# Slot accounting in the software planner for the two phase-B buffers that stay live across a plan flush

A Trainium2 kernel in Tile, reviewed for correctness before it was run.

## The reference

~~~python
import math
import jax, jax.numpy as jnp
from jax import lax
import numpy as np
D_MODEL = 1024
BATCH = 1
SEQ = 1024
DEPTH = 1
DEC_BATCH = 1
DEC_SEQ = 4096
PAST_LEN = 128
HEAD_DIM = 64
N_HEADS = 8
KV_HEADS = 2
GROUP = N_HEADS // KV_HEADS
D_ATTN = N_HEADS * HEAD_DIM
D_KV = KV_HEADS * HEAD_DIM
D_CONV = D_MODEL // 2
CONV_GROUPS = 8
D_MIX = D_ATTN + D_CONV
WINDOW = 128
BLOCK = 128
KEY_SPAN = BLOCK + 2 * WINDOW
CONV_K = 31
CONV_PAD = (CONV_K - 1) // 2
PROJ_WIDTH = D_ATTN + 2 * D_KV + D_ATTN + 2 * D_CONV + D_CONV
SPLITS = (D_ATTN, D_ATTN + D_KV, D_ATTN + 2 * D_KV, 2 * D_ATTN + 2 * D_KV,
          2 * D_ATTN + 2 * D_KV + 2 * D_CONV)
EPS = 1e-6
NEG = -1e30
kernel_name = "hymba_swa_conformer_encoder"
def rms_norm(x, g):
    xf = x.astype(jnp.float32)
    y = xf * lax.rsqrt(jnp.mean(xf * xf, axis=-1, keepdims=True) + EPS)
    return (y * g.astype(jnp.float32)).astype(x.dtype)
def layer_norm(x, g, b):
    xf = x.astype(jnp.float32)
    mu = jnp.mean(xf, axis=-1, keepdims=True)
    var = jnp.mean(jnp.square(xf - mu), axis=-1, keepdims=True)
    y = (xf - mu) * lax.rsqrt(var + EPS)
    return (y * g.astype(jnp.float32) + b.astype(jnp.float32)).astype(x.dtype)
def alibi_slopes(n):
    return jnp.asarray([2.0 ** (-8.0 * (h + 1) / n) for h in range(n)], dtype=jnp.float32)
def windowed_gqa(q, k, v, sink):
    B, L, H, Dh = q.shape
    nblk = L // BLOCK
    qb = q.reshape(B, nblk, BLOCK, KV_HEADS, GROUP, Dh)
    kp = jnp.pad(k, ((0, 0), (WINDOW, WINDOW), (0, 0), (0, 0)))
    vp = jnp.pad(v, ((0, 0), (WINDOW, WINDOW), (0, 0), (0, 0)))
    scale = 1.0 / math.sqrt(Dh)
    slopes = alibi_slopes(N_HEADS).reshape(KV_HEADS, GROUP)[:, :, None, None]
    sk = sink.astype(jnp.float32).reshape(KV_HEADS, GROUP)[:, :, None, None]
    qi_idx = jnp.arange(BLOCK)[:, None]
    kj_idx = jnp.arange(KEY_SPAN)[None, :]
    dist = qi_idx - kj_idx + WINDOW
    adist = jnp.abs(dist)
    bias = -slopes * adist.astype(jnp.float32)
    def one_block(i):
        qi = lax.dynamic_index_in_dim(qb, i, axis=1, keepdims=False)
        ki = lax.dynamic_slice_in_dim(kp, i * BLOCK, KEY_SPAN, axis=1)
        vi = lax.dynamic_slice_in_dim(vp, i * BLOCK, KEY_SPAN, axis=1)
        s = jnp.einsum('bqkgd,bskd->bkgqs', qi, ki,
                       preferred_element_type=jnp.float32) * scale + bias
        key_pos = i * BLOCK - WINDOW + kj_idx
        valid = (adist <= WINDOW) & (key_pos >= 0) & (key_pos < L)
        s = jnp.where(valid, s, NEG)
        m = jnp.maximum(jnp.max(s, axis=-1, keepdims=True), sk)
        p = jnp.exp(s - m)
        denom = jnp.sum(p, axis=-1, keepdims=True) + jnp.exp(sk - m)
        w = (p / denom).astype(v.dtype)
        return jnp.einsum('bkgqs,bskd->bqkgd', w, vi)
    out = lax.map(one_block, jnp.arange(nblk))
    return jnp.transpose(out, (1, 0, 2, 3, 4, 5)).reshape(B, L, H * Dh)
def conformer_conv(u, dw_w, dw_b, ln_g, ln_b):
    val, gate = jnp.split(u, 2, axis=-1)
    h = val * jax.nn.sigmoid(gate)
    h = lax.conv_general_dilated(h, dw_w[:, None, :], window_strides=(1,),
                                 padding=[(CONV_PAD, CONV_PAD)],
                                 dimension_numbers=('NWC', 'WIO', 'NWC'),
                                 feature_group_count=D_CONV) + dw_b
    h = layer_norm(h, ln_g, ln_b)
    return jax.nn.silu(h)
def hybrid_layer(x, norm_g, w_in, sink, dw_w, dw_b, ln_g, ln_b, w_out):
    B, L, _ = x.shape
    h = rms_norm(x, norm_g)
    proj = h @ w_in
    q, k, v, g_attn, u_conv, g_conv = jnp.split(proj, SPLITS, axis=-1)
    q = q.reshape(B, L, N_HEADS, HEAD_DIM)
    k = k.reshape(B, L, KV_HEADS, HEAD_DIM)
    v = v.reshape(B, L, KV_HEADS, HEAD_DIM)
    attn = windowed_gqa(q, k, v, sink)
    conv = conformer_conv(u_conv, dw_w, dw_b, ln_g, ln_b)
    mix = jnp.concatenate([attn * jax.nn.silu(g_attn),
                           conv * jax.nn.silu(g_conv)], axis=-1)
    return x + mix @ w_out
def trunk(x, norm_g, w_in, attn_sink, dw_w, dw_b, conv_ln_g, conv_ln_b, w_out, final_g):
    for l in range(DEPTH):
        x = hybrid_layer(x, norm_g[l], w_in[l], attn_sink[l], dw_w[l], dw_b[l],
                         conv_ln_g[l], conv_ln_b[l], w_out[l])
    return rms_norm(x, final_g)
def setup_inputs(seed: int = 0) -> dict:
    key = jax.random.key(seed)
    ks = jax.random.split(key, 12)
    f32 = jnp.float32
    x_prompt = jax.random.normal(ks[0], (BATCH, SEQ, D_MODEL), f32)
    x_sample = jax.random.normal(ks[1], (DEC_BATCH, DEC_SEQ, D_MODEL), f32)
    norm_g = 1.0 + 0.02 * jax.random.normal(ks[2], (DEPTH, D_MODEL), f32)
    w_in = jax.random.normal(ks[3], (DEPTH, D_MODEL, PROJ_WIDTH), f32) * D_MODEL ** -0.5
    attn_sink = 0.5 * jax.random.normal(ks[4], (DEPTH, N_HEADS), f32)
    dw_w = jax.random.normal(ks[5], (DEPTH, CONV_K, D_CONV), f32) * CONV_K ** -0.5
    dw_b = 0.02 * jax.random.normal(ks[6], (DEPTH, D_CONV), f32)
    conv_ln_g = 1.0 + 0.02 * jax.random.normal(ks[7], (DEPTH, D_CONV), f32)
    conv_ln_b = 0.02 * jax.random.normal(ks[8], (DEPTH, D_CONV), f32)
    w_out = jax.random.normal(ks[9], (DEPTH, D_MIX, D_MODEL), f32) * D_MIX ** -0.5
    final_g = 1.0 + 0.02 * jax.random.normal(ks[10], (D_MODEL,), f32)
    return {"x_prompt": x_prompt, "x_sample": x_sample, "norm_g": norm_g, "w_in": w_in,
            "attn_sink": attn_sink, "dw_w": dw_w, "dw_b": dw_b, "conv_ln_g": conv_ln_g,
            "conv_ln_b": conv_ln_b, "w_out": w_out, "final_g": final_g}
def reference(x_prompt, x_sample, norm_g, w_in, attn_sink, dw_w, dw_b, conv_ln_g, conv_ln_b,
              w_out, final_g):
    y_prompt = trunk(x_prompt, norm_g, w_in, attn_sink, dw_w, dw_b, conv_ln_g, conv_ln_b,
                     w_out, final_g)
    y_sample = trunk(x_sample, norm_g, w_in, attn_sink, dw_w, dw_b, conv_ln_g, conv_ln_b,
                     w_out, final_g)
    return (y_prompt, y_sample)
_drawn_inputs = setup_inputs
def setup_inputs(seed=0):
    import zlib
    import numpy as np
    out = dict(_drawn_inputs(seed))
    spreads = {}
    factors = {'norm_g': 6.787,
     'attn_sink': 8.0,
     'dw_b': 18.662,
     'conv_ln_g': 34.932,
     'conv_ln_b': 35.617,
     'final_g': 8.497}
    for name, (base, spread) in spreads.items():
        noise = np.random.default_rng([zlib.crc32(name.encode()), seed]).standard_normal(out[name].shape)
        drawn = base * np.exp(spread * noise) if base else spread * noise
        out[name] = __import__('jax').numpy.asarray(drawn.astype(out[name].dtype))
    for name, factor in factors.items():
        out[name] = (out[name] * factor).astype(out[name].dtype)
    return out
~~~

## The kernel before

This version deadlocked:

~~~text
DeadlockException: Deadlock detected!
Tile x16B_6101_11844 (needed by I-11845, InstDMACopy from kernel.py::182) is waiting for a slot of tag 'x16B' of pool 'pxB' (bufs=1); all of that tag's slots are held by x16B_5662_11689.
If the tiles on a line above must be live at the same time, raise bufs= for their tag or give some of them another tag.
  line 712, in kernel: with tile.TileContext(nc) as tc:
~~~

~~~python
import math
from contextlib import ExitStack
import concourse.bass as bass
import concourse.tile as tile
from concourse import mybir
from concourse._compat import with_exitstack
from concourse.masks import make_identity
F16 = mybir.dt.float16
F32 = mybir.dt.float32
F32R = mybir.dt.float32r
I32 = mybir.dt.int32
AF = mybir.ActivationFunctionType
ALU = mybir.AluOpType
AX = mybir.AxisListType
P = 128
D = 1024
KD = D // P
H = 8
DH = 64
G = 512
NB = G // P
TAPS = 31
PAD = 15
HALO = P + PAD
HW = HALO + G + PAD
EPS = 1e-6
XSCALE = 2.0 ** 8
NT_A = 10
NT_B = 12
T_K, T_V, T_Q, T_G = 0, 1, 2, 6
INF = float("inf")
class Buf:
    def __init__(self, tag, make, t=None):
        self.tag, self.make, self.t = tag, make, t
        self.state, self.left, self.last, self.live = {}, 0, 0.0, make is None
class Op:
    __slots__ = ("eng", "cost", "fn", "prio", "seq", "ndep", "succ", "ready", "start", "end", "alloc", "bufs")
class Plan:
    LAT = {"PE": 0.0, "ACT": 90.0, "DVE": 70.0, "POOL": 60.0, "SP": 0.0}
    CROSS = 200.0
    NEAR = 60.0
    def __init__(self, tc):
        self.tc, self.ops, self.seq, self.shift = tc, [], 0, 0.0
        self.free = {e: 0.0 for e in self.LAT}
        self.dma = 0.0
        self.slots, self.queue = {}, {}
    def buf(self, pool, shape, dtype, tag, bufs):
        b = Buf(tag, True)
        n = self.seq
        b.make = lambda: pool.tile(shape, dtype, tag=tag, name=f"{tag}_{n}", bufs=bufs)
        if tag not in self.slots:
            self.slots[tag], self.queue[tag] = [0.0] * bufs, []
        return b
    def op(self, eng, cost, fn, r=(), w=()):
        o = Op()
        self.seq += 1
        o.eng, o.cost, o.fn, o.seq, o.prio = eng, cost, fn, self.seq, self.seq + self.shift
        o.succ, o.ready, o.end, o.start, o.alloc, o.bufs = [], 0.0, None, None, [], []
        deps = set()
        for items, write in ((r, False), (w, True)):
            for it in items:
                b, key = it if isinstance(it, tuple) else (it, None)
                if b.make and not b.state:
                    self.queue[b.tag].append(b)
                for k, (wr, rd) in b.state.items():
                    if key is None or k is None or k == key:
                        if wr is not None:
                            deps.add(wr)
                        if write:
                            deps.update(rd)
                if write:
                    if key is None:
                        b.state = {None: (o, [])}
                    else:
                        b.state[key] = (o, [])
                else:
                    b.state.setdefault(key, (None, []))[1].append(o)
                if b not in o.bufs:
                    o.bufs.append(b)
                    b.left += 1
        deps.discard(o)
        o.ndep = 0
        for d in deps:
            if d.end is None:
                d.succ.append(o)
                o.ndep += 1
            else:
                o.ready = max(o.ready, self._arrive(d, o))
        self.ops.append(o)
        return o
    def _arrive(self, d, o):
        return d.end + (self.LAT[d.eng] if d.eng == o.eng else self.CROSS)
    def _avail(self, o):
        t, taken = o.ready, {}
        for b in o.bufs:
            if b.live:
                continue
            s, n = self.slots[b.tag], taken.get(b.tag, 0)
            if len(s) <= n or self.queue[b.tag][n] is not b:
                return INF
            t = max(t, sorted(s)[n])
            taken[b.tag] = n + 1
        return t
    def flush(self):
        cand = {e: [o for o in self.ops if o.eng == e and o.ndep == 0] for e in self.free}
        left, order = len(self.ops), []
        while left:
            best = None
            for e, c in cand.items():
                f = self.free[e]
                for o in c:
                    s = max(f, self._avail(o))
                    if s == INF:
                        continue
                    k = (max(s, f + self.NEAR), o.prio)
                    if best is None or k[0] < best[0][0] or (k[0] == best[0][0] and e == best[2].eng and k[1] < best[0][1]):
                        best = (k, s, o)
            if best is None:
                raise RuntimeError(f"the plan has no instruction that can start: {[(e, o.seq, [b.tag for b in o.alloc]) for e, c in cand.items() for o in c][:20]}")
            _, s, o = best
            cand[o.eng].remove(o)
            left -= 1
            o.start = s
            if o.eng == "SP":
                self.free["SP"] = s + 60.0
                self.dma = max(self.dma, s + 1000.0) + o.cost
                o.end = self.dma + 1000.0
            else:
                self.free[o.eng] = o.end = s + o.cost
            for b in o.bufs:
                if not b.live:
                    b.live = True
                    o.alloc.append(b)
                    self.slots[b.tag].remove(min(self.slots[b.tag]))
                    self.queue[b.tag].pop(0)
            for b in o.bufs:
                b.left -= 1
                b.last = max(b.last, o.end)
                if b.left == 0 and b.tag in self.slots:
                    self.slots[b.tag].append(b.last + self.CROSS)
            for n in o.succ:
                n.ndep -= 1
                n.ready = max(n.ready, self._arrive(o, n))
                if n.ndep == 0:
                    cand[n.eng].append(n)
            order.append(o)
        with self.tc.manual_schedule():
            for o in sorted(order, key=lambda o: (o.start, o.seq)):
                for b in o.alloc:
                    b.t = b.make()
                o.fn()
        self.ops = []
def c_act(n, aps=0):
    return 50.0 + 0.834 * n + 93.0 * aps
def c_dve(n, aps=0):
    return 69.0 + n / 0.96 + 61.0 * aps
def c_dve2(n, aps=0):
    return 69.0 + n / 1.92 + 61.0 * aps
@with_exitstack
def hymba_kernel(ctx, tc, x_p, x_s, w_in, norm_g, sink, dw_w, vecs, w_out, final_g, dist, y_p, y_s):
    nc = tc.nc
    V, S, T, GP = nc.vector, nc.scalar, nc.tensor, nc.gpsimd
    PSUM = bass.MemoryType.PSUM
    pl = Plan(tc)
    seqs = [(x_p, y_p, x_p.shape[0]), (x_s, y_s, x_s.shape[0])]
    groups = []
    for si, (_, _, L) in enumerate(seqs):
        for g in range(L // G):
            groups.append((si, g, L // G))
    NG = len(groups)
    def pool(stack, name, side="left", space=None):
        kw = {} if space is None else {"space": space}
        return stack.enter_context(tc.tile_pool(name=name, bufs=1, side=side, reuse_waits="tile", **kw))
    cst = pool(ctx, "cst")
    dram = ctx.enter_context(tc.tile_pool(name="dram", bufs=1, space=bass.MemoryType.DRAM))
    psq = pool(ctx, "psq", space=PSUM)
    def perm(shape, dtype, name):
        return Buf(None, None, cst.tile(shape, dtype, name=name))
    def dbuf(shape, dtype, tag):
        return Buf(None, None, dram.tile(shape, dtype, tag=tag, name=tag))
    def dma(dst, src, nbytes, r, w):
        pl.op("SP", nbytes / 360.0, lambda: nc.sync.dma_start(dst(), src()), r=r, w=w)
    ident = cst.tile([P, P], F32, name="ident")
    make_identity(nc, ident)
    ones = cst.tile([1, P], F32, name="ones")
    V.memset(ones, 1.0)
    ng = perm([P, KD], F32, "ng")
    vec_b = perm([P, 3, 4], F32, "vec_sb")
    taps_b = perm([P, 4, TAPS], F32, "taps")
    ucol_b = perm([P, 22], F32, "ucol")
    ucolh_b = perm([P, 22], F32, "ucolh")
    qcol_b = perm([P, H], F32, "qcol")
    sink_b = perm([P, H], F32, "sink_sb")
    ucol, ucolh, qcol, vec_sb, taps, sink_sb = (b.t for b in (ucol_b, ucolh_b, qcol_b, vec_b, taps_b, sink_b))
    stA1, stA2, stB = ExitStack(), ExitStack(), ExitStack()
    wtsA = pool(stA1, "wtsA")
    stg = pool(stA1, "stg")
    pxA = pool(stA1, "pxA")
    smx = pool(stA1, "smx")
    pat = pool(stA2, "pat", side="right")
    psA = pool(stA2, "psA", side="right", space=PSUM)
    def small(pl_pool, n, tag, bufs=4, dt=F32, p=P):
        return pl.buf(pl_pool, [p, n], dt, tag, bufs)
    def rsqrt(sp, dst, v, eng, pre):
        en, cost = (V, 90.0) if eng == "DVE" else (GP, 270.0)
        yi = small(sp, 1, "rs_" + pre + "i", 2, I32)
        pl.op(eng, cost, lambda: en.tensor_scalar(yi.t, v.t.bitcast(I32), -0.5, 1597463007.0, ALU.mult, ALU.add), [v], [yi])
        cur, view = yi, (lambda b: b.t.bitcast(F32))
        for it in range(3):
            a, b = small(sp, 1, "rs_" + pre + "a", 2), small(sp, 1, "rs_" + pre + "b", 2)
            y = dst if it == 2 else small(sp, 1, "rs_" + pre + "y", 2)
            def step(cur=cur, view=view, a=a, b=b, y=y):
                pl.op(eng, cost + 80, lambda: en.tensor_scalar(a.t, view(cur), view(cur), v.t, ALU.mult, ALU.mult), [cur, v], [a])
                pl.op(eng, cost - 20, lambda: en.tensor_scalar(b.t, a.t, -0.5, 1.5, ALU.mult, ALU.add), [a], [b])
                pl.op(eng, cost, lambda: en.tensor_scalar(y.t, view(cur), b.t, None, ALU.mult), [cur, b], [y])
            step()
            cur, view = y, (lambda b: b.t)
    def weight(c, early):
        if early:
            w = pl.buf(pat, [P, KD, P], F32, ("pe", "sg")[c % 2], 2)
        else:
            w = pl.buf(stg, [P, KD, P], F32, "stage", 1)
        dma(lambda: w.t, lambda: w_in[c], 524288, [], [w])
        pl.op("POOL", 1900, lambda: GP.tensor_tensor(w.t, w.t, ng.t[:, :, None].to_broadcast([P, KD, P]), ALU.mult), [ng, w], [w])
        mx = small(smx, 1, "w_mx", 2)
        pl.op("DVE", 1140, lambda: V.tensor_reduce(mx.t, w.t, AX.XY, ALU.max, apply_absolute_value=True), [w], [mx])
        ptag = "s" if early else "pt"
        pt = pl.buf(psA, [P, 4, P], F32, ptag, 2)
        pl.op("PE", 110, lambda: T.transpose(pt.t[0:1, 0, :], mx.t, ident), [mx], [pt])
        m1, e2 = small(smx, 1, "w_m1", 2, p=1), small(smx, 2, "w_e2", 2, p=1)
        pl.op("DVE", 210, lambda: V.tensor_reduce(m1.t, pt.t[0:1, 0, :], AX.X, ALU.max), [pt], [m1])
        pl.op("DVE", 75, lambda: V.tensor_scalar(m1.t, m1.t, 1e-30, None, ALU.max), [m1], [m1])
        pl.op("DVE", 75, lambda: V.tensor_scalar(e2.t[:, 0:1].bitcast(I32), m1.t.bitcast(I32), 0x7F800000, None, ALU.bitwise_and), [m1], [e2])
        pl.op("DVE", 75, lambda: V.tensor_scalar(e2.t[:, 1:2].bitcast(I32), e2.t[:, 0:1].bitcast(I32), 0x7F800000, None, ALU.bitwise_xor), [e2], [e2])
        pb = pl.buf(psA, [P, 4, P], F32, ptag, 2)
        pl.op("PE", 230, lambda: T.matmul(pb.t[:, 0, 0:2], ones, e2.t, start=True, stop=True), [e2], [pb])
        sg = small(smx, 1, "w_sg", 2)
        pl.op("DVE", 75, lambda: V.tensor_scalar(ucol[:, c : c + 1], pb.t[:, 0, 0:1], 2.0 ** -13 / XSCALE, None, ALU.mult), [pb], [(ucol_b, c)])
        pl.op("DVE", 75, lambda: V.tensor_scalar(ucolh[:, c : c + 1], pb.t[:, 0, 0:1], 2.0 ** -14 / XSCALE, None, ALU.mult), [pb], [(ucolh_b, c)])
        pl.op("DVE", 75, lambda: V.tensor_scalar(sg.t, pb.t[:, 0, 1:2], 2.0 ** 12, None, ALU.mult), [pb], [sg])
        if early:
            w16 = pl.buf(wtsA, [P, 2, KD, P], F16, f"wA{c}", 1)
            pl.op("ACT", c_act(1024, 1), lambda: S.activation(w16.t[:, 0], w.t, AF.Copy, scale=sg.t), [w, sg], [w16])
            pl.op("DVE", c_dve(1024, 1), lambda: V.scalar_tensor_tensor(w16.t[:, 1], w.t, sg.t, w16.t[:, 0], ALU.mult, ALU.subtract), [w, sg, w16], [w16])
            return w16
        w16 = pl.buf(stg, [P, 2, KD, P], F16, "split", 1)
        pl.op("ACT", c_act(1024, 1), lambda: S.activation(w.t, w.t, AF.Copy, scale=sg.t), [w, sg], [w])
        pl.op("ACT", c_act(1024), lambda: S.activation(w16.t[:, 0], w.t, AF.Copy), [w], [w16])
        pl.op("POOL", 1900, lambda: GP.tensor_tensor(w16.t[:, 1], w.t, w16.t[:, 0], ALU.subtract), [w, w16], [w16])
        wd = dbuf([P, 2 * KD * P], F16, f"wd{c}")
        dma(lambda: wd.t, lambda: w16.t.rearrange("p a k c -> p (a k c)"), 524288, [w16], [wd])
        return wd
    def split_wout(k):
        w = pl.buf(stg, [P, KD, P], F32, "stage", 1)
        wf = lambda: w.t.rearrange("p a b -> p (a b)")
        dma(wf, lambda: w_out[:, k, :], 524288, [], [w])
        if k < 4:
            pl.op("ACT", c_act(1024, 1), lambda: S.activation(wf(), wf(), AF.Copy, scale=ucolh[:, T_G + k : T_G + k + 1]), [w, (ucolh_b, T_G + k)], [w])
        hi = pl.buf(stg, [P, D], F32R, "split", 1)
        pl.op("ACT", c_act(1024), lambda: S.activation(hi.t, wf(), AF.Copy), [w], [hi])
        pl.op("POOL", 1900, lambda: GP.tensor_tensor(wf().bitcast(F32R), wf(), hi.t.bitcast(F32), ALU.subtract), [w, hi], [w])
        od = dbuf([P, 2, D], F32, f"od{k}")
        dma(lambda: od.t[:, 0], lambda: hi.t.bitcast(F32), 524288, [hi], [(od, 0)])
        dma(lambda: od.t[:, 1], wf, 524288, [w], [(od, 1)])
        return od
    def inproj(w16, x16):
        ps = pl.buf(psq, [P, G], F32, "mm", 2)
        for k in range(KD):
            def mm(k=k):
                for i, (a, b) in enumerate(((0, 0), (0, 1), (1, 0))):
                    T.matmul(ps.t, w16.t[:, a, k, :], x16.t[:, b, k, :], start=(k == 0 and i == 0), stop=(k == KD - 1 and i == 2))
            pl.op("PE", 648, mm, [w16, x16], [ps])
        return ps
    xscr, mscr = {}, {}
    dist_b = Buf(None, None, pat.tile([P, 3 * P], F32, name="dist_sb"))
    def new_x16(gi):
        return pl.buf(pxA, [P, 2, KD, G], F16, "x16", 2)
    def prep_x(gi, x16, b, eng="POOL", stag=None):
        si, g, _ = groups[gi]
        src = seqs[si][0]
        row = (g * NB + b) * P
        xb = pl.buf(pxA, [P, D], F32, "xb", 2) if stag is None else pl.buf(pat, [P, D], F32, stag, 2)
        dma(lambda: xb.t, lambda: src[row : row + P, :], 524288, [], [xb])
        sq = pl.buf(pxA, [P, D], F16, "sq", 1)
        ms, v, rs = small(smx, 1, "ms", 2), small(smx, 1, "msv", 2), small(smx, 1, "xrs", 2)
        pl.op("ACT", c_act(1024) + 100, lambda: S.activation(sq.t, xb.t, AF.Square, scale=1.0 / math.sqrt(D), accum_out=ms.t), [xb], [sq, ms])
        en = V if eng == "DVE" else GP
        pl.op(eng, 80 if eng == "DVE" else 250, lambda: en.tensor_scalar(v.t, ms.t, EPS, XSCALE ** -2, ALU.add, ALU.mult), [ms], [v])
        rsqrt(smx, rs, v, eng, "x")
        pl.op("ACT", c_act(1024, 1), lambda: S.activation(xb.t, xb.t, AF.Copy, scale=rs.t), [xb, rs], [xb])
        for hf in range(2):
            def half(hf=hf):
                pt = pl.buf(psA, [P, 4, P], F32, "pt", 2)
                def tr():
                    for k in range(4):
                        kk = hf * 4 + k
                        T.transpose(pt.t[:, k, :], xb.t[:, kk * P : (kk + 1) * P], ident)
                pl.op("PE", 440, tr, [xb], [pt])
                dst = lambda a: x16.t[:, a, hf * 4 : hf * 4 + 4, b * P : (b + 1) * P]
                pl.op("ACT", c_act(512), lambda: S.activation(dst(0), pt.t, AF.Copy), [pt], [(x16, (b, hf, 0))])
                pl.op("DVE", c_dve(512), lambda: V.tensor_tensor(dst(1), pt.t, dst(0), ALU.subtract), [pt, (x16, (b, hf, 0))], [(x16, (b, hf, 1))])
            half()
        if b == NB - 1:
            xd = dbuf([P, 2 * KD * G], F16, f"xd{gi}")
            dma(lambda: xd.t, lambda: x16.t.rearrange("p a k t -> p (a k t)"), 2097152, [x16], [xd])
            xscr[gi] = xd
    def new_group(gi):
        return {
            "k": pl.buf(pat, [P, 4, 2 * P + G], F32R, "kst", 2),
            "v": pl.buf(pat, [P, NB, 4, DH], F32R, "vst", 2),
            "q": pl.buf(pat, [P, H, G], F32R, "qst", 2),
            "sg": pl.buf(pat, [P, 4, G], F32, "sg", 2),
        }
    lo_half, hi_half = slice(0, 64), slice(64, 128)
    def group_proj(gi, x16, own, prev, t):
        si, g, _ = groups[gi]
        kst, vst, qst, sg = own["k"], own["v"], own["q"], own["sg"]
        ps = inproj(wA[t], x16)
        u = ucol[:, t : t + 1]
        if t == T_K:
            if g > 0:
                pk = prev["k"]
                pl.op("ACT", c_act(1024), lambda: S.activation(kst.t[:, :, 0 : 2 * P], pk.t[:, :, G : G + 2 * P].bitcast(F32), AF.Copy), [pk], [(kst, "halo")])
            for kv in range(2):
                def one(kv=kv):
                    r, o = (lo_half, hi_half) if kv == 0 else (hi_half, lo_half)
                    hi = lambda: kst.t[:, 2 * kv, 2 * P :]
                    lo = lambda: kst.t[:, 2 * kv + 1, 2 * P :]
                    pl.op("ACT", c_act(512, 1), lambda: S.activation(hi()[r], ps.t[r], AF.Copy, scale=u[r]), [ps, (ucol_b, t)], [(kst, (kv, 0))])
                    pl.op("ACT", c_act(512, 1), lambda: S.activation(hi()[o], ps.t[r], AF.Copy, scale=u[r]), [ps], [(kst, (kv, 1))])
                    pl.op("DVE", c_dve(512, 1), lambda: V.scalar_tensor_tensor(lo()[r], ps.t[r], u[r], hi()[r].bitcast(F32), ALU.mult, ALU.subtract), [ps, (kst, (kv, 0))], [(kst, (kv, 2))])
                    pl.op("DVE", c_dve(512, 1), lambda: V.scalar_tensor_tensor(lo()[o], ps.t[r], u[r], hi()[r].bitcast(F32), ALU.mult, ALU.subtract), [ps, (kst, (kv, 0))], [(kst, (kv, 3))])
                one()
        elif t == T_V:
            vt = pl.buf(pat, [P, G], F32, "vt", 1)
            pl.op("ACT", c_act(512, 1), lambda: S.activation(vt.t, ps.t, AF.Copy, scale=u), [ps, (ucol_b, t)], [vt])
            pt = pl.buf(psA, [P, 4, P], F32, "pt", 2)
            def tr():
                for b in range(NB):
                    T.transpose(pt.t[:, b, :], vt.t[:, b * P : (b + 1) * P], ident)
            pl.op("PE", 440, tr, [vt], [pt])
            pv = lambda: pt.t.rearrange("p b (k d) -> p b k d", k=2)
            pl.op("ACT", c_act(512), lambda: S.activation(vst.t[:, :, 0::3, :], pv(), AF.Copy), [pt], [(vst, 0)])
            pl.op("DVE", c_dve(512), lambda: V.tensor_tensor(vst.t[:, :, 1:3, :], pv(), vst.t[:, :, 0::3, :].bitcast(F32), ALU.subtract), [pt, (vst, 0)], [(vst, 1)])
        elif t < T_G:
            for kv in range(2):
                def one(kv=kv):
                    r, o = (lo_half, hi_half) if kv == 0 else (hi_half, lo_half)
                    h = t - T_Q + 4 * kv
                    qc = qcol[:, h : h + 1]
                    pl.op("ACT", c_act(512, 1), lambda: S.activation(qst.t[r, h, :], ps.t[r], AF.Copy, scale=qc[r]), [ps, (qcol_b, h)], [(qst, (h, 0))])
                    pl.op("DVE", c_dve(512, 1), lambda: V.scalar_tensor_tensor(qst.t[o, h, :], ps.t[r], qc[r], qst.t[r, h, :].bitcast(F32), ALU.mult, ALU.subtract), [ps, (qst, (h, 0))], [(qst, (h, 1))])
                one()
        else:
            j = t - T_G
            th = pl.buf(pat, [P, G], F32, "th", 1)
            pl.op("ACT", c_act(512, 1), lambda: S.activation(th.t, ps.t, AF.Tanh, scale=ucolh[:, t : t + 1]), [ps, (ucolh_b, t)], [th])
            pl.op("DVE", c_dve(512), lambda: V.scalar_tensor_tensor(sg.t[:, j, :], th.t, 1.0, ps.t, ALU.add, ALU.mult), [th, ps], [(sg, j)])
    def attention(gi, qb, cur, prev):
        si, g, n_g = groups[gi]
        ab = g * NB + qb
        last = n_g * NB - 1
        owner = cur if qb >= 0 else prev
        qcols = slice((qb % NB) * P, (qb % NB + 1) * P)
        kbs = [j for j in (-1, 0, 1) if 0 <= ab + j <= last]
        n = len(kbs) * P
        kc0 = (qb + kbs[0]) * P + 2 * P
        d0 = (kbs[0] + 1) * P
        qst, kst = owner["q"], cur["k"]
        O = []
        for kv in range(2):
            def one(kv=kv):
                pe = pl.buf(pat, [P, 4, 3 * P], F32, "pe", 2)
                m, nm, dl, es, den, rc = (small(smA, 4, t) for t in ("m", "nm", "dl", "es", "den", "rc"))
                for hh in range(4):
                    def score(hh=hh):
                        h = kv * 4 + hh
                        s = pl.buf(psA, [P, 4, P], F32, "s", 2)
                        sv = lambda: s.t.rearrange("p a b -> p (a b)")[:, :n]
                        def mm():
                            q = qst.t[:, h, qcols]
                            T.matmul(sv(), q, kst.t[:, 2 * kv, kc0 : kc0 + n], start=True, stop=False)
                            T.matmul(sv(), q, kst.t[:, 2 * kv + 1, kc0 : kc0 + n], start=False, stop=True)
                        pl.op("PE", n * 0.85, mm, [(qst, (h, 0)), (qst, (h, 1)), kst], [s])
                        pl.op("DVE", 116 + n / 0.96, lambda: V.tensor_tensor_reduce(
                            pe.t[:, hh, :n], sv(), dist_b.t[:, d0 : d0 + n], 2.0 ** -(h + 1),
                            sink_sb[:, h : h + 1], ALU.add, ALU.max, m.t[:, hh : hh + 1],
                        ), [s, dist_b, sink_b], [(pe, hh), (m, hh)])
                    score()
                pl.op("DVE", 75, lambda: V.tensor_scalar(nm.t, m.t, -1.0, None, ALU.mult), [m], [nm])
                pl.op("DVE", 75, lambda: V.tensor_tensor(dl.t, sink_sb[:, 4 * kv : 4 * kv + 4], m.t, ALU.subtract), [m], [dl])
                pl.op("ACT", 100, lambda: S.activation(es.t, dl.t, AF.Exp), [dl], [es])
                for hh in range(4):
                    pl.op("ACT", 240 + 0.834 * n, lambda hh=hh: S.activation(
                        pe.t[:, hh, :n], pe.t[:, hh, :n], AF.Exp, bias=nm.t[:, hh : hh + 1], accum_out=den.t[:, hh : hh + 1]), [nm, (pe, hh)], [(pe, hh), (den, hh)])
                pl.op("DVE", 75, lambda: V.tensor_tensor(den.t, den.t, es.t, ALU.add), [den, es], [den])
                pl.op("DVE", 95, lambda: V.reciprocal(rc.t, den.t), [den], [rc])
                for hh in range(4):
                    pl.op("DVE", c_dve2(n, 1), lambda hh=hh: V.tensor_scalar(pe.t[:, hh, :n], pe.t[:, hh, :n], rc.t[:, hh : hh + 1], None, ALU.mult), [rc, (pe, hh)], [(pe, hh)])
                o = pl.buf(psA, [P, 4, P], F32, "o", 2)
                for i, kb in enumerate(kbs):
                    def part(i=i, kb=kb):
                        pt = pl.buf(psA, [P, 4, P], F32, "pt", 2)
                        def tr():
                            for hh in range(4):
                                T.transpose(pt.t[:, hh, :], pe.t[:, hh, i * P : (i + 1) * P], ident)
                        pl.op("PE", 440, tr, [pe], [pt])
                        ph = pl.buf(pat, [P, 4, P], F32R, "ph", 2)
                        plo = pl.buf(pat, [P, 4, P], F32R, "pl", 2)
                        pl.op("ACT", c_act(512), lambda: S.activation(ph.t, pt.t, AF.Copy), [pt], [ph])
                        pl.op("DVE", c_dve(512), lambda: V.tensor_tensor(plo.t, pt.t, ph.t.bitcast(F32), ALU.subtract), [pt, ph], [plo])
                        vb = qb + kb
                        vst = (cur if vb >= 0 else prev)["v"]
                        vv = lambda: vst.t[:, vb % NB, 2 * kv : 2 * kv + 2, :].rearrange("p a d -> p (a d)")
                        pl.op("PE", 216, lambda: T.matmul(o.t, vv(), ph.t, start=(i == 0), stop=False), [ph, vst], [o])
                        pl.op("PE", 216, lambda: T.matmul(o.t, vv(), plo.t, start=False, stop=(i == len(kbs) - 1)), [plo, vst], [o])
                    part()
                O.append(o)
            one()
        t1, t2 = pl.buf(pat, [P, 4, P], F32, "t1", 1), pl.buf(pat, [P, 4, P], F32, "t2", 1)
        mx = pl.buf(pat, [P, 2, 4, P], F32R, "mx", 1)
        sg = owner["sg"]
        for kv in range(2):
            def fold(kv=kv):
                r, o = (lo_half, hi_half) if kv == 0 else (hi_half, lo_half)
                pl.op("ACT", c_act(512), lambda: S.activation(t1.t[r], O[kv].t[o], AF.Copy), [O[kv]], [(t1, kv)])
                pl.op("DVE", c_dve(512), lambda: V.tensor_tensor(t2.t[r], O[kv].t[r], t1.t[r], ALU.add), [O[kv], (t1, kv)], [(t2, kv)])
            fold()
        pl.op("DVE", c_dve(512), lambda: V.tensor_tensor(t2.t, t2.t, sg.t[:, :, qcols], ALU.mult), [t2, sg], [t2])
        pl.op("ACT", c_act(512), lambda: S.activation(mx.t[:, 0], t2.t, AF.Copy), [t2], [(mx, 0)])
        pl.op("DVE", c_dve(512), lambda: V.tensor_tensor(mx.t[:, 1], t2.t, mx.t[:, 0].bitcast(F32), ALU.subtract), [t2, (mx, 0)], [(mx, 1)])
        md = dbuf([P, 1024], F32, f"md{si}_{ab}")
        dma(lambda: md.t, lambda: mx.t.rearrange("p a j t -> p (a j t)").bitcast(F32), 524288, [mx], [md])
        mscr[si, ab] = md
    smA = pool(stA2, "smA", side="right")
    wA, wd, od = [], {}, {}
    x16 = {0: new_x16(0)}
    prep_x(0, x16[0], 0, "DVE")
    dma(lambda: ng.t, lambda: norm_g, 4096, [], [ng])
    for b in range(1, NB):
        prep_x(0, x16[0], b, "DVE", None if b < 2 else "kst")
    own = {0: new_group(0)}
    for c in range(NT_A):
        wA.append(weight(c, True))
        if c == T_V:
            dma(lambda: sink_sb, lambda: sink, 4096, [], [sink_b])
            dma(lambda: dist_b.t, lambda: dist, 196608, [], [dist_b])
            dma(lambda: vec_sb, lambda: vecs, 6144, [], [vec_b])
            dma(lambda: taps, lambda: dw_w, 63488, [], [taps_b])
        if T_Q <= c < T_G:
            for kv in range(2):
                def scale(h=c - T_Q + 4 * kv, c=c):
                    pl.op("DVE", 75, lambda: V.tensor_scalar(qcol[:, h : h + 1], ucol[:, c : c + 1], 2.0 ** (h + 1) / 8.0, None, ALU.mult), [(ucol_b, c)], [(qcol_b, h)])
                scale()
        if c % 2 == 1:
            group_proj(0, x16[0], own[0], None, c - 1)
            group_proj(0, x16[0], own[0], None, c)
        if c == 2:
            x16[1] = new_x16(1)
        if c >= 3 and c % 2 == 1:
            prep_x(1, x16[1], (c - 3) // 2)
    def slot(gi, blocks, i, qb):
        nb = len(blocks)
        attention(gi, qb, own[gi], own.get(gi - 1))
        if gi + 2 < NG:
            for b in range(i * NB // nb, (i + 1) * NB // nb):
                prep_x(gi + 2, x16[gi + 2], b)
        if gi + 1 < NG:
            for t in range(i * NT_A // nb, (i + 1) * NT_A // nb):
                group_proj(gi + 1, x16[gi + 1], own[gi + 1], own[gi], t)
    def blocks_of(gi):
        _, g, n_g = groups[gi]
        return list(range(-1 if g > 0 else 0, NB if g == n_g - 1 else NB - 1))
    for gi in range(NG - 1):
        if gi + 1 < NG:
            own[gi + 1] = new_group(gi + 1)
        if gi + 2 < NG:
            x16[gi + 2] = new_x16(gi + 2)
        blocks = blocks_of(gi)
        for i, qb in enumerate(blocks):
            slot(gi, blocks, i, qb)
        if gi < 6:
            for c in (2 * gi, 2 * gi + 1):
                wd[c] = weight(NT_A + c, False)
        else:
            for k in range(3 * (gi - 6), min(KD, 3 * (gi - 6) + 3)):
                od[k] = split_wout(k)
    pl.flush()
    stA1.close()
    wtsB, pxB = pool(ctx, "wtsB"), pool(ctx, "pxB")
    wB = []
    for c in range(NT_B):
        def load(c=c):
            t = pl.buf(wtsB, [P, 2, KD, P], F16, f"wB{c}", 1)
            dma(lambda: t.t.rearrange("p a k c -> p (a k c)"), lambda: wd[c].t, 524288, [wd[c]], [t])
            wB.append(t)
        load()
    def start_b(gi, prev):
        si, g, n_g = groups[gi]
        x16 = pl.buf(pxB, [P, 2, KD, G], F16, "x16B", 1)
        xd = xscr[gi]
        dma(lambda: x16.t.rearrange("p a k t -> p (a k t)"), lambda: xd.t, 2097152, [xd], [x16])
        h = pl.buf(pxB, [P, 4, HW], F32, "h", 2)
        if g == 0:
            pl.op("POOL", 300, lambda: GP.memset(h.t[:, :, 0:HALO], 0.0), [], [(h, "a")])
        else:
            ph = prev["h"]
            pl.op("ACT", c_act(572), lambda: S.activation(h.t[:, :, 0:HALO], ph.t[:, :, G : G + HALO], AF.Copy), [ph], [(h, "a")])
        if g == n_g - 1:
            pl.op("POOL", 100, lambda: GP.memset(h.t[:, :, HALO + G :], 0.0), [], [(h, "b")])
        return {"h": h, "x": x16}
    def glu(cur, j):
        h = cur["h"]
        pv = inproj(wB[2 * j], cur["x"])
        pg = inproj(wB[2 * j + 1], cur["x"])
        th = lambda: h.t[:, j, HALO : HALO + G]
        cg = NT_A + 2 * j + 1
        pl.op("ACT", c_act(512, 1), lambda: S.activation(th(), pg.t, AF.Tanh, scale=ucolh[:, cg : cg + 1]), [pg, (ucolh_b, cg)], [(h, j)])
        pl.op("DVE", c_dve(512), lambda: V.scalar_tensor_tensor(th(), th(), 1.0, pv.t, ALU.add, ALU.mult), [pv, (h, j)], [(h, j)])
    def conv_gate(cur, j):
        ps = inproj(wB[8 + j], cur["x"])
        sgc = cur["sgc"]
        c = NT_A + 8 + j
        pl.op("ACT", c_act(512, 1), lambda: S.activation(sgc.t[:, j, :], ps.t, AF.Silu, scale=ucol[:, c : c + 1]), [ps, (ucol_b, c)], [(sgc, j)])
    for j in range(4):
        def tap(j=j, c=NT_A + 2 * j):
            pl.op("DVE", 100, lambda: V.tensor_scalar(taps[:, j, :], taps[:, j, :], ucolh[:, c : c + 1], None, ALU.mult), [taps_b, (ucolh_b, c)], [(taps_b, j)])
        tap()
    for i, qb in enumerate(blocks_of(NG - 1)):
        attention(NG - 1, qb, own[NG - 1], own[NG - 2])
    curs = {0: start_b(0, None)}
    for j in range(4):
        glu(curs[0], j)
    pl.flush()
    stA2.close()
    pb, smB = pool(ctx, "pb", side="right"), pool(ctx, "smB", side="right")
    psB = pool(ctx, "psB", side="right", space=PSUM)
    fg = Buf(None, None, pb.tile([P, D], F32, name="fg"))
    dma(lambda: fg.t, lambda: final_g, 524288, [], [fg])
    wo = Buf(None, None, pb.tile([P, KD, 2, D], F32R, name="wo"))
    for k in range(KD):
        def load(k=k):
            dma(lambda: wo.t[:, k].bitcast(F32), lambda: od[k].t, 1048576, [od[k]], [(wo, k)])
        load()
    def gates(cur):
        cur["sgc"] = pl.buf(pb, [P, 4, G], F32, "sgc", 2)
        for j in range(4):
            conv_gate(cur, j)
    def conv_chunk(b0, nb, cur):
        n = nb * P
        o0 = (b0 + 1) * P
        h = cur["h"]
        acc = [pl.buf(pb, [P, G], F32, f"acc{j}", 2 if j < 2 else 1) for j in range(4)]
        for pair in ((0, 1), (2, 3)):
            for k in range(TAPS):
                for j in pair:
                    def tap(j=j, k=k):
                        a = acc[j]
                        w = taps[:, j, k : k + 1]
                        src = lambda: h.t[:, j, o0 + k : o0 + k + n]
                        hr = [(h, j), (h, "a"), (h, "b")]
                        if k == 0:
                            pl.op("DVE", c_dve2(n, 2), lambda: V.tensor_scalar(a.t[:, :n], src(), w, vec_sb[:, 0, j : j + 1], ALU.mult, ALU.add), hr + [(taps_b, j), vec_b], [a])
                        else:
                            pl.op("DVE", c_dve(n, 1), lambda: V.scalar_tensor_tensor(a.t[:, :n], src(), w, a.t[:, :n], ALU.mult, ALU.add), hr + [a], [a])
                    tap()
        return acc
    def ln_stats(acc, off):
        c = pl.buf(psB, [P, 4, P], F32, "c", 1)
        def tr():
            for j in range(4):
                T.transpose(c.t[:, j, :], acc[j].t[:, off : off + P], ident)
        pl.op("PE", 440, tr, acc, [c])
        st, mv, v, rs, nmr = (small(smB, n, t, 2) for n, t in ((6, "bst"), (2, "mv"), (1, "lv"), (1, "lrs"), (1, "nmr")))
        pl.op("DVE", c_dve(512), lambda: V.bn_stats(st.t, c.t.rearrange("p j t -> p (j t)")), [c], [st])
        pl.op("DVE", 85, lambda: V.bn_aggr(mv.t, st.t), [st], [mv])
        pl.op("POOL", 200, lambda: GP.tensor_scalar(v.t, mv.t[:, 1:2], EPS, None, ALU.add), [mv], [v])
        rsqrt(smB, rs, v, "POOL", "l")
        pl.op("POOL", 270, lambda: GP.tensor_scalar(nmr.t, mv.t[:, 0:1], rs.t, -1.0, ALU.mult, ALU.mult), [mv, rs], [nmr])
        xn = pl.buf(pb, [P, 4, P], F32, "xn", 2)
        pl.op("ACT", c_act(512, 2), lambda: S.activation(xn.t, c.t, AF.Identity, bias=nmr.t, scale=rs.t), [c, nmr, rs], [xn])
        return xn
    def ln_act(qb, xn, cur, prev):
        sgc = (cur if qb >= 0 else prev)["sgc"]
        bk = pl.buf(psB, [P, 4, P], F32, "bk", 1)
        def tr():
            for j in range(4):
                T.transpose(bk.t[:, j, :], xn.t[:, j, :], ident)
        pl.op("PE", 440, tr, [xn], [bk])
        z = pl.buf(pb, [P, 4, P], F32, "xn", 2)
        mc = pl.buf(pb, [P, 2, 4, P], F32R, "mc", 2)
        for j in range(4):
            def act(j=j):
                pl.op("ACT", c_act(128, 2), lambda: S.activation(z.t[:, j, :], bk.t[:, j, :], AF.Silu, bias=vec_sb[:, 2, j : j + 1], scale=vec_sb[:, 1, j : j + 1]), [bk, vec_b], [(z, j)])
            act()
        pl.op("DVE", c_dve(512), lambda: V.tensor_tensor(z.t, z.t, sgc.t[:, :, (qb % NB) * P : (qb % NB + 1) * P], ALU.mult), [z, sgc], [z])
        pl.op("ACT", c_act(512), lambda: S.activation(mc.t[:, 0], z.t, AF.Copy), [z], [(mc, 0)])
        pl.op("DVE", c_dve(512), lambda: V.tensor_tensor(mc.t[:, 1], z.t, mc.t[:, 0].bitcast(F32), ALU.subtract), [z, (mc, 0)], [(mc, 1)])
        return mc
    def out_mm(po, m, k0):
        for k in range(k0, k0 + 4):
            for a, b in ((0, 0), (0, 1), (1, 0)):
                def mm(k=k, a=a, b=b):
                    for hf in range(2):
                        T.matmul(
                            po[hf].t, m.t[:, a, k - k0, :], wo.t[:, k, b, hf * 512 : (hf + 1) * 512],
                            start=(k == 0 and a == 0 and b == 0), stop=(k == KD - 1 and a == 1),
                        )
                pl.op("PE", 432, mm, [(m, a) if k0 else m, (wo, k)], po)
    def out_first(gi, qb):
        si, g, n_g = groups[gi]
        ab = g * NB + qb
        src = seqs[si][0]
        xb = pl.buf(pb, [P, D], F32, "xy", 2)
        dma(lambda: xb.t, lambda: src[ab * P : (ab + 1) * P, :], 524288, [], [xb])
        ma = pl.buf(pb, [P, 2, 4, P], F32R, "ma", 1)
        md = mscr[si, ab]
        dma(lambda: ma.t.rearrange("p a j t -> p (a j t)").bitcast(F32), lambda: md.t, 524288, [md], [ma])
        po = [pl.buf(psB, [P, 512], F32, "po", 4) for _ in range(2)]
        out_mm(po, ma, 0)
        return xb, po
    def out_second(gi, qb, xb, po, mc):
        si, g, n_g = groups[gi]
        ab = g * NB + qb
        dst = seqs[si][1]
        out_mm(po, mc, 4)
        ms, v, rs = small(smB, 2, "ms2", 2), small(smB, 1, "v2", 2), small(smB, 1, "r2", 2)
        for hf in range(2):
            def half(hf=hf):
                xs = lambda: xb.t[:, hf * 512 : (hf + 1) * 512]
                pl.op("DVE", c_dve(512), lambda: V.tensor_tensor(xs(), xs(), po[hf].t, ALU.add), [po[hf], (xb, hf)], [(xb, hf)])
                sq = pl.buf(pb, [P, 4, P], F32, "xn", 2)
                pl.op("ACT", c_act(512) + 100, lambda: S.activation(sq.t.rearrange("p a b -> p (a b)"), xs(), AF.Square, scale=1.0 / math.sqrt(D), accum_out=ms.t[:, hf : hf + 1]), [(xb, hf)], [sq, (ms, hf)])
            half()
        pl.op("POOL", 250, lambda: GP.tensor_scalar(v.t, ms.t[:, 0:1], ms.t[:, 1:2], EPS, ALU.add, ALU.add), [ms], [v])
        rsqrt(smB, rs, v, "POOL", "o")
        pl.op("ACT", c_act(1024, 1), lambda: S.activation(xb.t, xb.t, AF.Copy, scale=rs.t), [xb, rs], [xb])
        pl.op("POOL", 2400, lambda: GP.tensor_tensor(xb.t, xb.t, fg.t, ALU.mult), [xb, fg], [xb])
        dma(lambda: dst[ab * P : (ab + 1) * P, :], lambda: xb.t, 524288, [xb], [])
    gates(curs[0])
    for gi in range(NG):
        si, g, n_g = groups[gi]
        if gi + 1 < NG:
            curs[gi + 1] = start_b(gi + 1, curs[gi])
            for j in range(4):
                glu(curs[gi + 1], j)
        cur, prev = curs[gi], curs.get(gi - 1)
        if g == 0:
            chunks = [(0, NB - 1)] if n_g > 1 else [(0, NB)]
        elif g == n_g - 1:
            chunks = [(-1, NB - 1), (NB - 2, 2)]
        else:
            chunks = [(-1, NB)]
        for b0, nb in chunks:
            acc = conv_chunk(b0, nb, cur)
            xn = {0: ln_stats(acc, 0)}
            mc = {0: ln_act(b0, xn[0], cur, prev)}
            if gi + 1 < NG and "sgc" not in curs[gi + 1]:
                gates(curs[gi + 1])
            if nb > 1:
                xn[1] = ln_stats(acc, P)
            for i in range(nb):
                xb, po = out_first(gi, b0 + i)
                if i + 1 < nb:
                    mc[i + 1] = ln_act(b0 + i + 1, xn[i + 1], cur, prev)
                if i + 2 < nb:
                    xn[i + 2] = ln_stats(acc, (i + 2) * P)
                out_second(gi, b0 + i, xb, po, mc[i])
    pl.flush()
_ORDER = ["x_p", "x_s", "w_in", "norm_g", "sink", "dw_w", "vecs", "w_out", "final_g", "dist"]
def kernel(**inputs):
    import numpy as np
    import concourse.bacc as bacc
    from concourse.bass_utils import run_bass_kernel_spmd
    a = {k: np.asarray(v) for k, v in inputs.items()}
    x_p, x_s = a["x_prompt"], a["x_sample"]
    bp, lp, _ = x_p.shape
    bs, ls, _ = x_s.shape
    w = a["w_in"][0]
    pair = lambda m: [m[:, (j + 4 * s) * DH : (j + 4 * s + 1) * DH] for j in range(4) for s in range(2)]
    q, k, v = w[:, 0:512], w[:, 512:640], w[:, 640:768]
    ga, val, gate, gc = w[:, 768:1280], w[:, 1280:1792], w[:, 1792:2304], w[:, 2304:2816]
    cols = [k, v] + pair(q) + pair(ga)
    for j in range(4):
        cols += [val[:, j * P : (j + 1) * P], gate[:, j * P : (j + 1) * P]]
    cols.append(gc)
    w = np.concatenate(cols, axis=1)
    wo = a["w_out"][0]
    rows = [wo[(j + 4 * s) * DH : (j + 4 * s + 1) * DH] for j in range(4) for s in range(2)] + [wo[512:]]
    wo = np.concatenate(rows, axis=0)
    col = lambda t, n: t.reshape(n, P).transpose(1, 0)
    qi, kj = np.arange(P)[:, None], np.arange(3 * P)[None, :]
    ad = np.abs(qi - kj + P)
    dist = np.where(ad <= P, -ad, -1e30).astype(np.float32)
    arrays = {
        "x_p": x_p.reshape(bp * lp, D),
        "x_s": x_s.reshape(bs * ls, D),
        "w_in": w.reshape(KD, P, 22, P).transpose(2, 1, 0, 3),
        "norm_g": col(a["norm_g"][0], KD),
        "sink": np.broadcast_to(a["attn_sink"][0][None, :], (P, H)),
        "dw_w": a["dw_w"][0].reshape(TAPS, 4, P).transpose(2, 1, 0),
        "vecs": np.stack([col(a[n][0], 4) for n in ("dw_b", "conv_ln_g", "conv_ln_b")], axis=1),
        "w_out": wo.reshape(KD, P, D).transpose(1, 0, 2),
        "final_g": np.broadcast_to(a["final_g"][None, :], (P, D)),
        "dist": dist,
    }
    arrays = {n: np.ascontiguousarray(t) for n, t in arrays.items()}
    nc = bacc.Bacc("TRN2", target_bir_lowering=False, num_devices=1)
    args = [nc.dram_tensor(n, arrays[n].shape, F32, kind="ExternalInput").ap() for n in _ORDER]
    args.append(nc.dram_tensor("y_p", (lp, D), F32, kind="ExternalOutput").ap())
    args.append(nc.dram_tensor("y_s", (ls, D), F32, kind="ExternalOutput").ap())
    with tile.TileContext(nc) as tc:
        hymba_kernel(tc, *args)
    r = run_bass_kernel_spmd(nc, [arrays], core_ids=[0])
    out = r.results[0]
    return out["y_p"].reshape(bp, lp, D), out["y_s"].reshape(bs, ls, D)
~~~

## The change

The planner orders all instructions itself and frees a buffer's slot once every operation traced so far on that buffer has run. The first group's `x16B` and `h` buffers are filled and partly used before one `pl.flush()` and used again after it, so the planner handed out their slots too early. `hold` adds a pending use to both buffers before the flush and `drop` removes it afterwards. The slots are then returned only when the last real use in the final phase has been planned.

~~~diff
--- before.py
+++ after.py
@@ -50,8 +50,14 @@
         b.make = lambda: pool.tile(shape, dtype, tag=tag, name=f"{tag}_{n}", bufs=bufs)
         if tag not in self.slots:
             self.slots[tag], self.queue[tag] = [0.0] * bufs, []
         return b
+    def hold(self, *bufs):
+        for b in bufs:
+            b.left += 1
+    def drop(self, *bufs):
+        for b in bufs:
+            b.left -= 1
     def op(self, eng, cost, fn, r=(), w=()):
         o = Op()
         self.seq += 1
         o.eng, o.cost, o.fn, o.seq, o.prio = eng, cost, fn, self.seq, self.seq + self.shift
@@ -530,9 +536,11 @@
         attention(NG - 1, qb, own[NG - 1], own[NG - 2])
     curs = {0: start_b(0, None)}
     for j in range(4):
         glu(curs[0], j)
+    pl.hold(curs[0]["x"], curs[0]["h"])
     pl.flush()
+    pl.drop(curs[0]["x"], curs[0]["h"])
     stA2.close()
     pb, smB = pool(ctx, "pb", side="right"), pool(ctx, "smB", side="right")
     psB = pool(ctx, "psB", side="right", space=PSUM)
     fg = Buf(None, None, pb.tile([P, D], F32, name="fg"))
~~~

## The check

The check is the build for the chip, then a run in the instruction-level simulator with its race detector on. The run must end, and the outputs must be finite and agree with the reference within bounds. The ways it can end:

A. it passes
B. a data race: two accesses to the same memory (SBUF, PSUM or DRAM) that nothing orders, a PSUM bank conflict among them
C. a semaphore race: a wait that different increments can meet, or an increment or clear that is not ordered with a wait and can change what the wait sees
D. deadlock or hang: instructions wait on each other for ever, whether the build finds the cycle, the simulator stops, or the run times out
E. NaN or inf turns up in an output or on the way
F. wrong values: finite, but they differ from the reference by more than the check allows
G. a read of memory that was never written or still holds another tile's data, or an access out of bounds
H. the build refuses the kernel: no space, an operand or instruction that the hardware rules do not allow, or a check of the builder such as low-precision accumulation
I. the chip stops the program with an error

## The review, before the run

**What the old deadlock was.** Tile names carry `self.seq` at `pl.buf`. One `gi = 0` trip traces 3 (`start_b`) + 72 (`glu`) + 124 taps + 16 + 8 + 36 (`gates`) + 16 + 132 (three `out_first`/`out_second`) + 32 operations, which is 439. This equals 6101 − 5662, so the waiting tile is group 2's `x16B` and the holder is group 1's.

The old plan credited group 0's slot twice: at the end of flush 2 and again after `gates(curs[0])` in flush 3. A tag with `bufs=1` then had two slots in the model. Group 2's load was therefore planned while group 1's tile was still needed.

**Does the change remove it?** `hold` raises `left` while traced uses are pending, so flush 2 leaves it at 1 and `if b.left == 0 and b.tag in self.slots` does not fire. `drop` brings it to 0 without appending. `gates(curs[0])` then adds 32 uses of x, and conv plus the halo copy add uses of h. Each reaches 0 exactly once, and neither buffer is left without a later use, so no slot is lost.

**Other buffers that cross a flush.**
- Flush 1 to 2: `own[8]` and `own[9]` (`kst`, `vst`, `qst`, `sg`) get a false credit, but flush 2 allocates none of those tags.
- Flush 2 to 3: each `wB{c}` tag has a single tile.
- `mm` tiles begin and end inside one flush.
- No tag name is shared by mistake between pools.

**Can the planner now get stuck with fewer slots?** Allocation follows trace order within a tag, so it is enough that flush 3's trace order fits.
- `x16B` (1): `gates(curs[gi+1])` comes before `start_b(gi+2)`. Fits.
- `h` (2): h[gi−1] is last used in trip gi−1, before h[gi+1] is written. Fits.
- `sgc` (2): the only `prev["sgc"]` use is `ln_act(-1)`, traced before `gates`. Fits.
- `acc2`/`acc3` (1): all `ln_stats` of a chunk precede the next chunk. Fits.
- `xn` (2): at most one normalised tile plus one `sq`. Fits.
- `mc` (2), `ma` (1), `po` (4), `c` and `bk` (1), `mm` (2) all fit.

**Does emission keep the plan's promise?** Operations are sorted by `(o.start, o.seq)`. An allocation starts no earlier than the old holder's last end plus 200, so every accessor of the old tile is emitted first. Tile should find no cycle.

**Space.** PSUM is 2 + 6 banks in both configurations. Final-phase SBUF is about 122880 (`pb`) + 49152 + 37824 + 1888 + 1024 = 212768 bytes against roughly 212992 (the Trainium skill's SBUF page gives about 208 KiB usable). This is very tight, but unchanged, and the old build reached instructions of this phase.

**Ranges.** The conv maximum index is 384 + 30 + 256 = 670 = `HW`. The halo copy 512..655 lies inside what `glu` writes. The unwritten `kst` halo for `g == 0` is never read, because `kbs` drops −1.

**Order not listed in the plan.** The second K copy omits `ucol_b`, but the `ucol` write precedes `sg` on the vector engine in priority. `sg` feeds the split that the projection needs. `dl` omits `sink_b`, yet depends on it through `m`. Tile still synchronises the real accesses, including the DRAM scratch.

**PSUM accumulation.** `out_mm` is serialised by its write dependence on `po`, with `start` only on the first matmul and `stop` on the last. `o` is handled the same way.

**Numerics.** The slope folding 2^(h+1)/8 with 2^-(h+1), the silu and GLU half factors through `ucolh`, and the XSCALE of 2^8 divided out in `ucol` are all consistent. The hi/lo splits keep precision. The rsqrt seed is coarse but has three Newton steps.

**Least trust.** The flush 2 to 3 boundary with `bufs=1` for `x16B`: this final phase has not yet been shown to schedule to its end.

A 82%, B 3%, C 1%, D 5%, E 1%, F 4%, G 2%, H 2%, I 0%

Forecast: A.

## The result

The version passed the check.

## Why

The two versions differ only in `hold`, `drop` and their two calls. The first stopped at build and the second passed, so the slot accounting across the flush decides the case.

**What went wrong before.** The tile numbers in the message are `self.seq` values, and 6101 − 5662 = 439. The trip `gi = 0` traces 439 operations from one `start_b` to the next. The similar trip `gi = 2` traces 438, because group 3 has no closing memset. The other trips have more blocks or more chunks. So the holder is group 1's `x16B` and the waiter is group 2's.

In code order the holder comes first. `start_b` fills it in trip `gi = 0`, and `glu` and `gates` of that trip read it. The waiter is filled afterwards, at the top of trip `gi = 1`.

The plan moved the waiter's load ahead of at least some of the holder's reads. Tile 11844 and I-11845 look like one shared counter. If so, 155 numbers separate the two tiles, while `glu` and `gates` of group 1 need 192 + 96 = 288 matmuls. The load waited for a slot that could come free only after reads planned behind it.

**Why the plan erred.** `self.slots[b.tag].append(b.last + self.CROSS)` runs whenever `b.left` reaches 0. For group 0's `x16B` that happened after `glu` in the second flush and again after `gates(curs[0])` in the third. A tag with `bufs=1` then had two slots in the model.

**What the change does.** `pl.hold(curs[0]["x"], curs[0]["h"])` leaves one pending use, so the second flush ends with `left` at 1 and returns nothing. `drop` lowers it to 0 without appending. The later uses raise it and return the slot once. The buffer `h` had the same double credit and gets the same cure.

**Why this yields a valid order.** An allocation starts no earlier than the old holder's last end plus 200. Emission follows `sorted(order, key=lambda o: (o.start, o.seq))`. Every access to the old tile is therefore emitted before the new tile's first write.

**Why the smaller model does not get stuck.** `gates(curs[gi + 1])` is traced in trip `gi`, before `start_b` of group `gi + 2`. One `x16B` slot is thus enough. Two `h` slots are enough because the previous group's last use falls in its own trip.

**Other buffers that cross a flush.** The buffers of `own[9]`, and those of `own[8]` except its `kst`, also get a false credit, but the second flush allocates none of their tags. Each `wB{c}` tag has a single tile, so its extra credit is never spent.

**Slips that would break it (all not run).**
- Without `drop`, the `x16B` slot never returns. Group 1's load then stays at `INF` in `_avail`, and the planner should raise its `RuntimeError`.
- Holding only `x` would leave three modelled `h` slots for two real ones, so the first write of an `h` tile could be planned too early.
- Moving `gates` past the next `start_b` and its `glu` would need two `x16B` tiles at once.

**What is not settled.** The early credit could also have put group 1's load before `gates(curs[0])`, yet the message names only the next pair. How the builder treats such an order is not shown. The full cycle through other engines is not printed, and the pass gives no error margins.

## On a chip

The Trainium skill's "ScalarE: Activation LUTs" measures `exp` up to 165 ULP from exact on inputs in [1, 2), and the softmax depends on it. Nothing shown covers the chip's float32r products, its float-to-int32 conversion in the `rsqrt` seed, or the time the kernel takes there.

## The review in hindsight

The forecast was right. The deciding step was counting one `gi = 0` trip as 439 operations and matching it to 6101 − 5662. That named the two tiles and led to the double credit. The review then followed `left` through `hold`, flush, `drop` and the later uses, and found one return for each buffer. It also looked for other buffers that cross a flush, which a review of the two edited lines alone would have skipped.

There are three small gaps. It listed `kst` for `own[8]`, whose uses all fall in the first flush, so that buffer gets no false credit. For `xn` it counted "at most one normalised tile plus one `sq`" and left out `z`, which `ln_act` takes under the same tag. The total is still two, since `ln_act` has finished with its `xn` and `z` before the next `sq` is traced. It also did not say why the message named group 2's load, although the early credit would have let group 1's load run ahead too.

## What to carry to other kernels

When a planner frees a buffer by counting the uses traced so far, check every buffer that is used on both sides of a flush, because its count can reach zero twice and give back one slot two times. List those buffers by tag and ask whether the tag is allocated again after the false credit; in this planner a credit that is not spent does no harm. When a pending use is added to stop this, confirm that it is removed and that a real use follows it, or the slot is never returned. Operation counts built into tile names can identify the waiter and the holder in a deadlock message.
